# A change to a kernel

A Trainium2 kernel in raw Bass. Each change is traced through the code before it is run; then its result is given, and at the end why.

## The inputs

From the reference program:

~~~python
D_MODEL = 1024
BATCH = 1
SEQ = 256
DEPTH = 2
CHUNK = 64
N_MIXERS = 2
N_SB_LAYERS = (DEPTH + 1) // 2
N_RG_LAYERS = DEPTH // 2
SB_HEADS = 16
SB_HEAD_DIM = D_MODEL // SB_HEADS
Q_BLOCK = 128
RG_WIDTH = D_MODEL
RG_BLOCKS = 16
RG_BLOCK_DIM = RG_WIDTH // RG_BLOCKS
RG_CONV = 4
RG_C = 8.0
D_FF = 4 * D_MODEL
EPS = 1e-6
DEPTH_2 = 1
N_META = 16
CONV_CH = 512
CONV_KERNEL = 31
RWKV_WIDTH = 512
RWKV_HEAD = 64
RWKV_HEADS = RWKV_WIDTH // RWKV_HEAD
RANK_W = 64
RANK_A = 64
RANK_G = 128
N_BRANCH = 2
SHIFT_TOTAL = 3 * RWKV_WIDTH + RANK_W + RANK_A + RANK_G
IN_SPLITS = [CONV_CH, 2 * CONV_CH, 2 * CONV_CH + SHIFT_TOTAL]
IN_TOTAL = 2 * CONV_CH + SHIFT_TOTAL + N_BRANCH * D_MODEL
RWKV_SPLITS = [RWKV_WIDTH, 2 * RWKV_WIDTH, 3 * RWKV_WIDTH, 3 * RWKV_WIDTH + RANK_W, 3 * RWKV_WIDTH + RANK_W + RANK_A]
PEER_HEADS = 8
PEER_NKEYS = 128
PEER_EXPERTS = PEER_NKEYS * PEER_NKEYS
PEER_DHALF = 128
PEER_TOPK = 16
TOK_BLOCK = 256
RMS_EPS = 1e-6
LN_EPS = 1e-5
GN_EPS = 64e-5
def setup_inputs(seed=0):
    out = dict(first_inputs(seed))
    for name, value in second_inputs(seed + 1).items():
        if name != "x":
            out[name + "_2"] = value
    return out
def setup_inputs(seed=0):
    import zlib
    import numpy as np
    out = dict(_drawn_inputs(seed))
    spreads = {}
    factors = {'rg_conv_b': 2.675,
     'rg_b_a': 53.542,
     'rg_b_x': 25.585,
     'g_mix_2': 3.629,
     'conv_b_2': 28.884,
     'conv_ln_g_2': 40.568,
     'conv_ln_b_2': 43.136,
     'w_up_2': 6.665,
     'k_k_2': 18.789,
     'k_a_2': 3.194,
     'gn_g_2': 49.368,
     'gn_b_2': 47.184,
     'g_ffn_2': 25.792,
     'g_final_2': 31.603}
    for name, (base, spread) in spreads.items():
        noise = np.random.default_rng([zlib.crc32(name.encode()), seed]).standard_normal(out[name].shape)
        drawn = base * np.exp(spread * noise) if base else spread * noise
        out[name] = __import__('jax').numpy.asarray(drawn.astype(out[name].dtype))
    for name, factor in factors.items():
        out[name] = (out[name] * factor).astype(out[name].dtype)
    return out
~~~

## The kernel

This version passes the check below. Parts that the changes do not touch are left out, as marked.

~~~python
import math
import concourse.bass as bass
from concourse import mybir
from contextlib import ExitStack
F32 = mybir.dt.float32
U32 = mybir.dt.uint32
ALU = mybir.AluOpType
ACT = mybir.ActivationFunctionType
AX = mybir.AxisListType
P = 128
D = 1024
KT = D // P
SEQ = 256
META = 16
TOK = META + SEQ
FF = 4 * D
HEADS = 16
HD = 64
CONV = 4
CK = 31
RW = 512
RT = RW // P
RH = RW // HD
CH = 64
NCH = 5
WT = NCH * CH
PADC = CH - META
ZT = 14
PH = 8
NK = 128
TOPK = 16
SEL = PH * TOPK
EPS, LN_EPS, GN_EPS = 1e-6, 1e-5, 64e-5
DECAY = -math.exp(-0.5)
LEVELS = 6
RING = 4
SLOT = 2048
BANKS = 8
GR = 16
NEG = -3.0e38
N_ROW_DMAS = 27
class Plan:
    def __init__(self):
        self.n, self.at, self.uses = 0, {}, [0] * BANKS
    def add(self, name, bank=None):
        b = self.n % BANKS if bank is None else bank
        self.n += 1
        self.at[name] = (self.n, b, self.uses[b])
        self.uses[b] += 1
    def loop(self, name, rounds, banks, more=0):
        self.at[name] = (self.n, list(banks), [self.uses[b] for b in banks])
        self.n += rounds * (len(banks) + more)
        for b in banks:
            self.uses[b] += rounds
def make_plan():
    plan = Plan()
    plan.add("par")
    for kt in range(KT):
        plan.add(f"xT{kt}")
    plan.add("ms0")
    for m in range(KT):
        plan.add(f"q{m}")
    for m in range(KT):
        plan.add(f"k{m}")
    for j in range(4):
        for tt in range(2):
# ... lines 67 to 104 left out
    for tt in range(3):
        for s in range(3):
            plan.add(f"nat{s}_{tt}")
    for tt in range(3):
# ... lines 109 to 112 left out
        for tt in range(3):
            plan.add(f"Y{lv}_{tt}")
        for tt in range(3):
# ... lines 116 to 118 left out
    for tt in range(3):
# ... lines 120 to 143 left out
    plan.add("ms6")
    for m in range(4):
        plan.add(f"key{m}")
    for m in range(2 * PH):
        plan.add(f"pq{m}")
    for tt in range(2):
        for m in range(4):
            plan.add(f"sc{tt}_{m}")
        for m in range(2):
            plan.add(f"xn{tt}_{m}")
        for m in range(2):
            plan.add(f"hn{tt}_{m}")
    return plan
SLOTS = {}
# ... lines 158 to 161 left out
    SLOTS[_name] = _at
    _at += _count
N_SLOTS = _at
RS_AT = {0: 1, 1: 2, 2: 3, 3: 4, 4: 5, 5: 6, "gn": 7, "ln": 8, 6: 9}
H_AT = {0: 0, 1: 1, 2: 2, 3: 3, 5: 4, 6: 5}
def make_release(plan):
    rel = {}
    def of(phase, *last_groups):
        for j, name in enumerate(last_groups):
            rel[SLOTS[phase] + j] = plan.at[name][0]
# ... lines 172 to 189 left out
def build(nc, x, norm_mix, norm_mlp, mlp_w1, mlp_w2, sb_w_qkv, sb_w_o, rg_w_in, rg_conv_w,
# ... lines 191 to 195 left out
    with ctx:
        def sb(name, shape, dt=F32):
            return ctx.enter_context(nc.sbuf_tensor(name, shape, dt))
        def sem(name):
            return ctx.enter_context(nc.semaphore(name))
        plan = make_plan()
        release = make_release(plan)
        bank = [ctx.enter_context(nc.psum_tensor(f"bank{b}", [P, 512], F32)) for b in range(BANKS)]
        wring = sb("wring", [P, RING, SLOT])
        xT = sb("xT", [P, KT, TOK])
# ... lines 206 to 209 left out
        par = sb("par", [P, 320])
# ... lines 211 to 230 left out
        ARENA = 30000
        arena = sb("arena", [P, ARENA])
        def area(at, *shape):
            size = math.prod(shape)
            assert at + size <= ARENA, (at, shape)
            flat = arena[:, at:at + size]
            if len(shape) == 1:
                return flat
            if len(shape) == 2:
                return flat.rearrange("p (a b) -> p a b", b=shape[1])
            return flat.rearrange("p (a b c) -> p a b c", b=shape[1], c=shape[2])
        xnat = area(0, 2, D)
        metanat = area(2048, D)
        rows = area(3072, 3, P)
# ... lines 245 to 253 left out
        U = area(0, RT, CK - 1 + TOK)
# ... lines 255 to 262 left out
        Nm, NT, X, XT, Y, MT = (area(10296 + 1536 * j, 3, RH, CH) for j in range(6))
# ... lines 264 to 266 left out
        GAB = area(10296, 2 * KT, SEQ)
# ... lines 268 to 270 left out
        keyT, pq = area(0, 2 * PH, NK), area(2048, 2 * PH, SEQ)
        hnat, fnat = area(6144, 2, D), area(8192, 2, D)
        sc, sc2 = area(10240, 2 * PH, NK), area(12288, 2 * PH, NK)
        cand, cand2 = area(14336, PH, TOPK * TOPK), area(16384, PH, TOPK * TOPK)
        oh = cand2.rearrange("p h n -> p (h n)").rearrange("p (s k) -> p s k", k=TOPK)
        topv, topf = area(18432, 2 * PH, TOPK), area(18688, 2 * PH, TOPK)
        bv, rowf, colf, i1f, i2f = (area(18944 + 128 * j, PH, TOPK) for j in range(5))
        psm = area(19608, PH)
        gsel, dots, coef = (area(19620 + 256 * j, 2, SEL) for j in range(3))
        dot16 = area(20388, GR)
        coef16 = area(20404, GR)
        fsq = area(20420, 4)
        gfin = area(12288, D)
        yacc = area(10240, D)
        junk = area(11264, D)
        g_arena = area(21800, GR // 2, D)
        io16 = sb("io16", [P, TOPK])
        topi = sb("topi", [P, 2 * PH, TOPK], U32)
        bi = sb("bi", [P, PH, TOPK], U32)
        bt = sb("bt", [P, PH, TOPK], U32)
        eidx = sb("eidx", [P, 2, SEL], U32)
        eix = [sb(f"eix{h}", [P, GR], U32) for h in range(2)]
        def grow(j):
            if j < 8:
                return wring[:, j // 2, (j % 2) * D:(j % 2 + 1) * D]
            return g_arena[:, j - 8, :]
        consts_built, pool_chain, act_chain, dve_chain = map(sem, (
            "consts_built", "pool_chain", "act_chain", "dve_chain"))
        x_loaded, rows_loaded, bd_loaded, updown_loaded, gfin_loaded = map(sem, (
            "x_loaded", "rows_loaded", "bd_loaded", "updown_loaded", "gfin_loaded"))
        w_loaded = [sem(f"w_loaded{j}") for j in range(RING)]
        group_done = sem("group_done")
        bank_free = [sem(f"bank_free{b}") for b in range(BANKS)]
        x_ready, sq_ready, mean_ready, rs_ready, h_ready = map(sem, (
            "x_ready", "sq_ready", "mean_ready", "rs_ready", "h_ready"))
# ... lines 306 to 313 left out
            "mt_ready", "yc_ready", "st_ready", "owk_ready", "osq_ready"))
        cy_ready, csq_ready, cin_ready, cin_sig, yb_in, mix_ready = map(sem, (
            "cy_ready", "csq_ready", "cin_ready", "cin_sig", "yb_in", "mix_ready"))
        sc_ready, io_ready, eidx_ready, gsel_ready, gsel_exp = map(sem, (
            "sc_ready", "io_ready", "eidx_ready", "gsel_ready", "gsel_exp"))
        row_loaded = [sem(f"row_loaded{j}") for j in range(GR)]
        rows_free, eix_copied, slot_seen, dot_saved, coef_copied, dots_ready, gelu_ready = map(sem, (
            "rows_free", "eix_copied", "slot_seen", "dot_saved", "coef_copied", "dots_ready", "gelu_ready"))
        y_ready2, fsum_ready, fin_ready, out_written = map(sem, (
            "y_ready2", "fsum_ready", "fin_ready", "out_written"))
        def norm_cols(j):
            return slice(0, TOK) if j == 5 else slice(META, TOK)
        real = slice(META, TOK)
        block = ctx.enter_context(nc.Block())
        def wait_group(eng, name):
            n, b, _ = plan.at[name]
            eng.wait_ge(group_done, n)
            return bank[b]
        def free(name):
            return bank_free[plan.at[name][1]]
        def wait_out(eng, *names):
            for name in names:
                _, b, used = plan.at[name]
                eng.wait_ge(bank_free[b], used + 1)
        @block.sync
        def _(sp_):
            def load(s, src, kt, cols):
                if s >= RING:
                    sp_.wait_ge(group_done, release[s - RING])
                dst = wring[:, s % RING, 0:kt * cols].rearrange("p (k n) -> p k n", n=cols)
                sp_.dma_start(dst, src).then_inc(w_loaded[s % RING], 16)
            def load_columns(name, w, c0, count):
                for j in range(count):
                    load(SLOTS[name] + j,
                         w.rearrange("(k p) n -> p k n", p=P)[:, :, c0 + 256 * j:c0 + 256 * (j + 1)], KT, 256)
            def loop_up(layer):
                s0, n0 = SLOTS[f"up{layer}"], plan.at[f"up{layer}"][0]
                w = mlp_w1[layer].rearrange("(k p) (r n) -> p k r n", p=P, n=256)
                with sp_.Fori(0, 4, 1) as i:
                    for j in range(4):
                        sp_.wait_ge(group_done, i * 8 + (n0 - 8 + 2 * (j + 1)))
                        sp_.dma_start(wring[:, (s0 + j) % RING, :].rearrange("p (k n) -> p k n", n=256),
                                      w[:, :, i * 4 + j, :]).then_inc(w_loaded[(s0 + j) % RING], 16)
            def loop_down(layer):
                s0, n0 = SLOTS[f"down{layer}"], plan.at[f"down{layer}"][0]
                w = mlp_w2[layer].rearrange("(q k p) (r n) -> q p k r n", p=P, k=KT, n=256)
                with sp_.Fori(0, 4, 1) as i:
                    for j in range(4):
                        sp_.wait_ge(group_done, i * 5 + (n0 - 5 + (j + 1 if j < 3 else 5)))
                        sp_.dma_start(wring[:, (s0 + j) % RING, :].rearrange("p (k n) -> p k n", n=256),
                                      w[j][:, :, i, :]).then_inc(w_loaded[(s0 + j) % RING], 16)
# ... lines 365 to 391 left out
            def link(ins):
                chain[0] += 1
                ins.then_inc(pool_chain, 1)
                pool.wait_ge(pool_chain, chain[0])
            g = nc.gpsimd
            def keep(t, pattern, base, mult, fill=0.0):
                link(g.affine_select(out=t, in_=t, compare_op=ALU.is_ge, fill=fill, base=base,
                                     pattern=pattern, channel_multiplier=mult))
# ... lines 400 to 415 left out
            def diagonal(dst, make):
                make()
                link(g.tensor_copy(dst[0:CH], mtmp[0:CH, 0:CH]))
                link(g.tensor_copy(dst[CH:P], mtmp[CH:P, CH:P]))
            def tri(step, base, mult):
                def make():
                    link(g.memset(mtmp, 1.0))
                    keep(mtmp, [[step, P]], base, mult)
                return make
# ... lines 425 to 433 left out
                def block_ts():
                    link(g.memset(mtmp, 1.0))
                    m4 = mtmp.rearrange("p (m h j) -> p m h j", h=2, j=b)
                    keep(m4, [[-2 * b, nb], [-P, 2], [0, b]], -b, 1)
                    keep(m4, [[2 * b, nb], [0, 2], [0, b]], 2 * b - 1, -1)
                def block_st():
                    link(g.memset(mtmp, 1.0))
                    m4 = mtmp.rearrange("p (m h j) -> p m h j", h=2, j=b)
                    keep(m4, [[-2 * b, nb], [P, 2], [0, b]], -P, 1)
                    keep(m4, [[2 * b, nb], [0, 2], [0, b]], b - 1, -1)
# ... lines 444 to 480 left out
        def _(act):
            chain = [0]
            a = nc.scalar
            def link(ins):
                chain[0] += 1
                ins.then_inc(act_chain, 1)
                act.wait_ge(act_chain, chain[0])
            act.dma_start(xnat, x[0].rearrange("(t p) n -> p t n", p=P)).then_inc(x_loaded, 16)
            act.dma_start(metanat[0:META, :], meta_tokens).then_inc(x_loaded, 16)
            def row(t, at, v, r):
                act.dma_start(rows[at:at + r, t, :], v.rearrange("(r p) -> r p", p=P)).then_inc(rows_loaded, 16)
            for v, src in enumerate((norm_mix[0], norm_mix[1], norm_mlp[0], norm_mlp[1], norm_final)):
                row(0, v * KT, src, KT)
# ... lines 494 to 497 left out
            act.dma_start(rows[0:CK * RT, 1, :],
                          conv_w[0].rearrange("t (r p) -> (t r) p", p=P)).then_inc(rows_loaded, 16)
            for v, src in enumerate((conv_b[0], conv_ln_g[0], conv_ln_b[0], w0[0], a0[0], k_k[0], k_a[0],
                                     r_k[0].rearrange("h n -> (h n)"), gn_g[0], gn_b[0])):
                row(2, v * RT, src, RT)
            row(2, 10 * RT, mu_shift[0], ZT)
            def norm(j):
                c = norm_cols(j)
                for kt in range(KT):
                    act.wait_ge(x_ready, KT * j + kt + 1)
                    a.activation(sq[:, kt, c], xT[:, kt, c], ACT.Square).then_inc(sq_ready, 1)
                act.wait_ge(mean_ready, j + 1)
                n = c.stop - c.start
                a.activation(rs[:, 0:n], rtmp[:, 0:n], ACT.Sqrt).then_inc(rs_ready, 1)
            norm(0)
            for m in range(KT):
                pb = wait_group(act, f"q{m}")
                a.activation(qT[:, m, :], pb[:, 0:SEQ], ACT.Copy, scale=HD ** -0.5).then_inc(free(f"q{m}"), 1)
            for i in range(HEADS + 1):
                if i < HEADS:
                    pb = wait_group(act, f"z{i}")
                    if i >= 2:
# ... lines 520 to 524 left out
                if i >= 1:
# ... lines 526 to 532 left out
                    a.activation(wexp[:, h % 2, :], bank[plan.at[f"z{h}"][1]][:, 0:384],
                                 ACT.Exp).then_inc(free(f"z{h}"), 1)
            norm(1)
            wait_out(act, "par")
            lam = par[:, 12 * KT:13 * KT]
            link(a.activation(lamc[:, 0, :], lam, ACT.Abs))
# ... lines 539 to 626 left out
            for m in range(2 * PH):
                pb = wait_group(act, f"pq{m}")
                a.activation(pq[:, m, :], pb[:, 0:SEQ], ACT.Copy).then_inc(free(f"pq{m}"), 1)
            for tt in range(2):
                for dst, nm in ((fnat, "xn"), (hnat, "hn")):
                    for m in range(2):
                        pb = wait_group(act, f"{nm}{tt}_{m}")
                        a.activation(dst[:, tt, 512 * m:512 * (m + 1)], pb[:, :], ACT.Copy).then_inc(free(f"{nm}{tt}_{m}"), 1)
                act.wait_ge(sc_ready, tt + 1)
                act.wait_ge(gsel_ready, 2 * tt + 1)
                g3 = gsel[:, tt, :]
                a.activation(g3, g3, ACT.Exp).then_inc(gsel_exp, 1)
            act.wait_ge(gsel_ready, 4)
            act.dma_start(gfin, g_final.partition_broadcast(P)).then_inc(gfin_loaded, 16)
            for tt in range(2):
                act.wait_ge(dots_ready, tt + 1)
                a.activation(coef[:, tt, :], dots[:, tt, :], ACT.Gelu).then_inc(gelu_ready, 1)
                act.wait_ge(y_ready2, 2 * tt + 1)
                a.activation(junk, yacc, ACT.Square, accum_out=fsq[:, 0:1]).then_inc(fsum_ready, 1)
                act.wait_ge(y_ready2, 2 * tt + 2)
                a.activation(fsq[:, 2:3], fsq[:, 1:2], ACT.Sqrt).then_inc(fsum_ready, 1)
        @block.vector
        def _(dve):
            chain = [0]
            v = nc.vector
            def link(ins):
                chain[0] += 1
                ins.then_inc(dve_chain, 1)
                dve.wait_ge(dve_chain, chain[0])
            def mark(ins):
                chain[0] += 1
                ins.then_inc(dve_chain, 1)
            def settle():
                dve.wait_ge(dve_chain, chain[0])
            def pc(i, m):
                return par[:, i * KT + m:i * KT + m + 1]
            def pr(i, m):
                return par[:, 256 + RT * i + m:257 + RT * i + m]
            def norm(j, gain, dst=hT):
                c = norm_cols(j)
                n = c.stop - c.start
                pb = wait_group(dve, f"ms{j}")
                link(v.tensor_scalar(rtmp[:, 0:n], pb[:, 0:n], EPS, None, ALU.add))
                link(v.reciprocal(rtmp[:, 0:n], rtmp[:, 0:n]))
                dve.sem_inc(free(f"ms{j}"), 1)
                dve.sem_inc(mean_ready, 1)
                dve.wait_ge(rs_ready, RS_AT[j])
                for kt in range(KT):
                    ins = v.scalar_tensor_tensor(dst[:, kt, c], xT[:, kt, c], pc(gain, kt), rs[:, 0:n],
                                                 ALU.mult, ALU.mult)
                    ins.then_inc(h_ready if dst is hT else x_ready, 1)
            def residual(names):
                for kt, name in enumerate(names):
                    pb = wait_group(dve, name)
                    link(v.tensor_tensor(xT[:, kt, real], xT[:, kt, real], pb[:, 0:SEQ], ALU.add))
                    dve.sem_inc(free(name), 1)
                    dve.sem_inc(x_ready, 1)
            pb = wait_group(dve, "par")
            mark(v.tensor_copy(par[:, 0:15 * KT], pb[:, 0:15 * KT]))
            mark(v.tensor_copy(par[:, 128:128 + CK * RT], pb[:, 128:128 + CK * RT]))
            mark(v.tensor_copy(par[:, 256:256 + 10 * RT + ZT], pb[:, 256:256 + 10 * RT + ZT]))
            settle()
            dve.sem_inc(free("par"), 1)
            for kt in range(KT):
                pb = wait_group(dve, f"xT{kt}")
                link(v.tensor_copy(xT[:, kt, :], pb[:, 0:TOK]))
                dve.sem_inc(free(f"xT{kt}"), 1)
                dve.sem_inc(x_ready, 1)
            norm(0, 0)
            for m in range(KT):
                pb = wait_group(dve, f"k{m}")
# ... lines 698 to 839 left out
            def chunks(t):
                return t.rearrange("p m (c j) -> p (m c) j", j=CH)
# ... lines 842 to 859 left out
            def block_of(dst, src, which, tt):
                n = CH if tt == 0 else P
                return v.tensor_tensor(dst[0:n, tt], src[0:n, tt],
                                       lvl[0:n, which, :].unsqueeze(1).broadcast_to([n, RH, CH]), ALU.mult)
# ... lines 864 to 981 left out
                pb = wait_group(dve, f"key{m}")
                v.tensor_copy(keyT[:, 4 * m:4 * m + 4, :].rearrange("p a n -> p (a n)"),
                              pb[:, :]).then_inc(free(f"key{m}"), 1)
            for tt in range(2):
                for m in range(4):
                    pb = wait_group(dve, f"sc{tt}_{m}")
                    link(v.tensor_copy(sc[:, 4 * m:4 * m + 4, :].rearrange("p a n -> p (a n)"), pb[:, :]))
                    dve.sem_inc(free(f"sc{tt}_{m}"), 1)
                dve.sem_inc(sc_ready, 1)
                def top16(vals, idx, src, rest, n):
                    for a_ in range(n):
                        mark(v.max(vals[:, a_, 0:8], src[:, a_, :]))
                    settle()
                    for a_ in range(n):
                        mark(v.max_index(idx[:, a_, 0:8], vals[:, a_, 0:8], src[:, a_, :]))
                        mark(v.match_replace(rest[:, a_, :], vals[:, a_, 0:8], src[:, a_, :], NEG))
                    settle()
                    for a_ in range(n):
                        mark(v.max(vals[:, a_, 8:16], rest[:, a_, :]))
                    settle()
                    for a_ in range(n):
                        mark(v.max_index(idx[:, a_, 8:16], vals[:, a_, 8:16], rest[:, a_, :]))
                    settle()
                top16(topv, topi, sc, sc2, 2 * PH)
                link(v.tensor_copy(topf, topi[:]))
                tv = topv.rearrange("p (h c) k -> p h c k", c=2)
                for h in range(PH):
                    mark(v.tensor_tensor(cand[:, h, :].rearrange("p (i j) -> p i j", j=TOPK),
                                         tv[:, h, 0, :].unsqueeze(2).broadcast_to([P, TOPK, TOPK]),
                                         tv[:, h, 1, :].unsqueeze(1).broadcast_to([P, TOPK, TOPK]), ALU.add))
                settle()
                top16(bv, bi, cand, cand2, PH)
                link(v.tensor_scalar(bt[:], bi[:], 4, None, ALU.logical_shift_right))
                link(v.tensor_copy(rowf, bt[:]))
                link(v.tensor_scalar(bt[:], bi[:], TOPK - 1, None, ALU.bitwise_and))
                link(v.tensor_copy(colf, bt[:]))
                if tt == 0:
                    dve.wait_ge(io_ready, 1)
                tf = topf.rearrange("p (h c) k -> p h c k", c=2)
                for src, half, dst in ((rowf, 0, i1f), (colf, 1, i2f)):
                    link(v.tensor_tensor(oh, src.rearrange("p h s -> p (h s)").unsqueeze(2).broadcast_to([P, SEL, TOPK]),
                                         io16[:].unsqueeze(1).broadcast_to([P, SEL, TOPK]), ALU.is_equal))
                    for h in range(PH):
                        o_ = oh[:, TOPK * h:TOPK * (h + 1), :]
                        mark(v.tensor_tensor(o_, o_, tf[:, h, half, :].unsqueeze(1).broadcast_to([P, TOPK, TOPK]),
                                             ALU.mult))
                    settle()
                    link(v.tensor_reduce(dst.rearrange("p h s -> p (h s)"), oh, AX.X, ALU.add))
                link(v.scalar_tensor_tensor(i1f.rearrange("p h s -> p (h s)"), i1f.rearrange("p h s -> p (h s)"),
                                            float(NK), i2f.rearrange("p h s -> p (h s)"), ALU.mult, ALU.add))
                link(v.tensor_copy(eidx[:, tt, :], i1f.rearrange("p h s -> p (h s)")))
                dve.sem_inc(eidx_ready, 1)
                g3 = gsel[:, tt, :].rearrange("p (h s) -> p h s", s=TOPK)
                link(v.tensor_tensor(g3, bv, bv[:, :, 0:1].broadcast_to([P, PH, TOPK]), ALU.subtract))
                dve.sem_inc(gsel_ready, 1)
                dve.wait_ge(gsel_exp, tt + 1)
                link(v.tensor_reduce(psm, g3, AX.X, ALU.add))
                link(v.reciprocal(psm, psm))
                link(v.tensor_tensor(g3, g3, psm.unsqueeze(2).broadcast_to([P, PH, TOPK]), ALU.mult))
                dve.sem_inc(gsel_ready, 1)
            dve.sem_inc(rows_free, GR)
            for tt in range(2):
                first = 2 * tt * (SEL // GR)
                wait_out(dve, *[f"{nm}{tt}_{m}" for nm in ("xn", "hn") for m in range(2)])
                with dve.Fori(0, SEL // GR, 1) as i:
                    for j in range(GR):
                        dve.wait_ge(row_loaded[j], i * 16 + 16 * (first + 1))
                        v.tensor_tensor_reduce(out=junk, in0=grow(j), in1=fnat[:, tt, :], scale=1.0, scalar=0.0,
                                               op0=ALU.mult, op1=ALU.add,
                                               accum_out=dot16[:, j:j + 1]).then_inc(rows_free, 1)
                        dve.wait_ge(rows_free, i * GR + (GR * (first + 1) + j + 1))
                    v.tensor_copy(dots[:, tt, bass.ds(i * GR, GR)], dot16).then_inc(dot_saved, 1)
                    dve.wait_ge(dot_saved, i + (SEL // GR * tt + 1))
                dve.sem_inc(dots_ready, 1)
                dve.wait_ge(gelu_ready, tt + 1)
                link(v.tensor_tensor(coef[:, tt, :], coef[:, tt, :], gsel[:, tt, :], ALU.mult))
                if tt:
                    dve.wait_ge(out_written, 16 * tt)
                link(v.tensor_copy(yacc, hnat[:, tt, :]))
                first += SEL // GR
                with dve.Fori(0, SEL // GR, 1) as i:
                    v.tensor_copy(coef16, coef[:, tt, bass.ds(i * GR, GR)]).then_inc(coef_copied, 1)
                    dve.wait_ge(coef_copied, i + (SEL // GR * tt + 1))
                    for j in range(GR):
                        dve.wait_ge(row_loaded[j], i * 16 + 16 * (first + 1))
                        v.scalar_tensor_tensor(yacc, grow(j), coef16[:, j:j + 1], yacc, ALU.mult,
                                               ALU.add).then_inc(rows_free, 1)
                        dve.wait_ge(rows_free, i * GR + (GR * (first + 1) + j + 1))
                dve.sem_inc(y_ready2, 1)
                dve.wait_ge(fsum_ready, 2 * tt + 1)
# ... lines 1072 to 1079 left out
        def _(pe):
            mm = nc.tensor.matmul
            def open_bank(name):
                _, b, used = plan.at[name]
                if used:
                    pe.wait_ge(bank_free[b], used)
                return bank[b]
            def transposed(dst, src, n):
                return nc.tensor.transpose(dst, src, ident[0:n, 0:n])
            pe.wait_ge(consts_built, 1)
            pe.wait_ge(rows_loaded, 16 * N_ROW_DMAS)
            pb = open_bank("par")
            transposed(pb[:, 0:15 * KT], rows[0:15 * KT, 0, :], 15 * KT)
            transposed(pb[:, 128:128 + CK * RT], rows[0:CK * RT, 1, :], CK * RT)
            transposed(pb[:, 256:256 + 10 * RT + ZT], rows[0:10 * RT + ZT, 2, :],
                       10 * RT + ZT).then_inc(group_done, 1)
            pe.wait_ge(x_loaded, 32)
            for kt in range(KT):
                pb = open_bank(f"xT{kt}")
                cols = slice(kt * P, (kt + 1) * P)
                transposed(pb[:, 0:META], metanat[0:META, cols], META)
                for tt in range(2):
                    last = transposed(pb[:, META + tt * P:META + (tt + 1) * P], xnat[:, tt, cols], P)
                last.then_inc(group_done, 1)
            def norm(j):
                c = norm_cols(j)
                pb = open_bank(f"ms{j}")
                for kt in range(KT):
                    pe.wait_ge(sq_ready, KT * j + kt + 1)
                    last = mm(pb[:, 0:c.stop - c.start], mean_d[:], sq[:, kt, c], start=kt == 0, stop=kt == KT - 1)
                last.then_inc(group_done, 1)
            def slot(s, cols=256):
                pe.wait_ge(w_loaded[s % RING], 16 * (s // RING + 1))
                return wring[:, s % RING, :].rearrange("p (k n) -> p k n", n=cols)
            def project(names, s0, moving, kts, cols=256, ready=None):
                per = cols // P
                for g_, name in enumerate(names):
                    if g_ % per == 0:
                        w = slot(s0 + g_ // per, cols)
                    pb = open_bank(name)
                    for kt in range(kts):
                        if g_ == 0 and ready is not None:
                            pe.wait_ge(*ready(kt))
                        r = moving(kt)
                        last = mm(pb[:, 0:r.shape[-1]], w[:, kt, (g_ % per) * P:(g_ % per + 1) * P], r,
                                  start=kt == 0, stop=kt == kts - 1)
                    last.then_inc(group_done, 1)
            def h_real(kt):
                return hT[:, kt, real]
            def h_all(kt):
                return hT[:, kt, :]
            def h_wait(j):
                return lambda kt: (h_ready, KT * H_AT[j] + kt + 1)
            norm(0)
            project([f"q{m}" for m in range(KT)], SLOTS["qkv"], h_real, KT, ready=h_wait(0))
            project([f"k{m}" for m in range(KT)], SLOTS["qkv"] + 4, h_real, KT)
            for j in range(4):
# ... lines 1137 to 1223 left out
            def one(name, lhsT, rhs):
                pb = open_bank(name)
                mm(pb[:, 0:rhs.shape[-1]], lhsT, rhs, start=True, stop=True).then_inc(group_done, 1)
# ... lines 1227 to 1249 left out
            def head(t, h, c):
                return t[HD * (h % 2):HD * (h % 2 + 1), h // 2, CH * c:CH * (c + 1)]
            def chunks_of(tt):
                return [0] if tt == 0 else [2 * tt - 1, 2 * tt]
# ... lines 1254 to 1263 left out
            def per_chunk(name, left, right, tt):
                pb = open_bank(name)
                for half in range(len(chunks_of(tt))):
                    r_ = slice(CH * half, CH * (half + 1))
                    for h in range(RH):
                        last = mm(pb[r_, CH * h:CH * (h + 1)], left[r_, tt, h, :], right[r_, tt, h, :],
                                  start=True, stop=True)
                last.then_inc(group_done, 1)
# ... lines 1272 to 1349 left out
                for j in range(4):
                    last = transposed(pb[:, j * P:(j + 1) * P], w[:, 4 * m + j, :], P)
                last.then_inc(group_done, 1)
            project([f"pq{m}" for m in range(2 * PH)], SLOTS["w_q"], h_real, KT, ready=h_wait(6))
            wait_out(pe, *[f"key{m}" for m in range(4)])
            wait_out(pe, *[f"pq{m}" for m in range(2 * PH)])
            for tt in range(2):
                for m in range(4):
                    pb = open_bank(f"sc{tt}_{m}")
                    for j in range(4):
                        last = mm(pb[:, j * P:(j + 1) * P], pq[:, 4 * m + j, tt * P:(tt + 1) * P],
                                  keyT[:, 4 * m + j, :], start=True, stop=True)
                    last.then_inc(group_done, 1)
                for name, src in (("xn", hT), ("hn", xT)):
                    for m in range(2):
                        pb = open_bank(f"{name}{tt}_{m}")
# ... lines 1366 to 1369 left out
_INS = ['x', 'norm_mix', 'norm_mlp', 'mlp_w1', 'mlp_w2', 'sb_w_qkv', 'sb_w_o', 'rg_w_in', 'rg_conv_w',
# ... lines 1371 to 1375 left out
def kernel(**inputs):
# ... lines 1377 to 1382 left out
    for name in _INS:
        a = _np.ascontiguousarray(inputs[name])
        arrays[f"in_{name}_dram"] = a
        args.append(nc.dram_tensor(f"in_{name}_dram", a.shape, _mybir.dt.from_np(a.dtype), kind="ExternalInput").ap())
    shape = (1, SEQ, D)
    args.append(nc.dram_tensor("out_0_dram", shape, _mybir.dt.float32, kind="ExternalOutput").ap())
# ... lines 1389 to 1392 left out
~~~

## The check

Each version is built for the chip and then run in the instruction-level simulator with its race detector on. The run must end, and the outputs must be finite and agree with the reference within bounds. A version can fail by a data race, a semaphore race, a deadlock, NaN or inf, wrong values, a read of memory that it has not written, or a refusal by the build. The simulator fills memory that was never written with NaN and refuses most reads of bytes that still belong to an earlier tile.

## Change 1, to the kernel above

~~~diff
--- before.py
+++ after.py
@@ -54,9 +54,9 @@
             self.uses[b] += rounds
 def make_plan():
     plan = Plan()
-    plan.add("par")
     for kt in range(KT):
         plan.add(f"xT{kt}")
+    plan.add("par")
     plan.add("ms0")
     for m in range(KT):
         plan.add(f"q{m}")
@@ -144,11 +144,14 @@
     plan.add("ms6")
     for m in range(4):
         plan.add(f"key{m}")
-    for m in range(2 * PH):
-        plan.add(f"pq{m}")
+    for m in range(5):
+        for j in range(4 * m, min(4 * m + 4, 2 * PH)):
+            plan.add(f"pq{j}")
+        if m:
+            plan.add(f"sc0_{m - 1}")
     for tt in range(2):
-        for m in range(4):
-            plan.add(f"sc{tt}_{m}")
+        for m in range(4 if tt else 0):
+            plan.add(f"sc1_{m}")
         for m in range(2):
             plan.add(f"xn{tt}_{m}")
         for m in range(2):
@@ -282,12 +285,12 @@
         fsq = area(20420, 4)
         gfin = area(12288, D)
         yacc = area(10240, D)
-        junk = area(11264, D)
+        junk = area(20424, D)
         g_arena = area(21800, GR // 2, D)
         io16 = sb("io16", [P, TOPK])
         topi = sb("topi", [P, 2 * PH, TOPK], U32)
         bi = sb("bi", [P, PH, TOPK], U32)
-        bt = sb("bt", [P, PH, TOPK], U32)
+        bt, bt2 = sb("bt", [P, PH, TOPK], U32), sb("bt2", [P, PH, TOPK], U32)
         eidx = sb("eidx", [P, 2, SEL], U32)
         eix = [sb(f"eix{h}", [P, GR], U32) for h in range(2)]
         def grow(j):
@@ -314,8 +317,8 @@
             "mt_ready", "yc_ready", "st_ready", "owk_ready", "osq_ready"))
         cy_ready, csq_ready, cin_ready, cin_sig, yb_in, mix_ready = map(sem, (
             "cy_ready", "csq_ready", "cin_ready", "cin_sig", "yb_in", "mix_ready"))
-        sc_ready, io_ready, eidx_ready, gsel_ready, gsel_exp = map(sem, (
-            "sc_ready", "io_ready", "eidx_ready", "gsel_ready", "gsel_exp"))
+        io_ready, eidx_ready, gsel_ready, gsel_exp = map(sem, (
+            "io_ready", "eidx_ready", "gsel_ready", "gsel_exp"))
         row_loaded = [sem(f"row_loaded{j}") for j in range(GR)]
         rows_free, eix_copied, slot_seen, dot_saved, coef_copied, dots_ready, gelu_ready = map(sem, (
             "rows_free", "eix_copied", "slot_seen", "dot_saved", "coef_copied", "dots_ready", "gelu_ready"))
@@ -513,6 +516,7 @@
             for m in range(KT):
                 pb = wait_group(act, f"q{m}")
                 a.activation(qT[:, m, :], pb[:, 0:SEQ], ACT.Copy, scale=HD ** -0.5).then_inc(free(f"q{m}"), 1)
+            a.preload_act_table_set("natural_log_exp_and_others")
             for i in range(HEADS + 1):
                 if i < HEADS:
                     pb = wait_group(act, f"z{i}")
@@ -632,11 +636,12 @@
                     for m in range(2):
                         pb = wait_group(act, f"{nm}{tt}_{m}")
                         a.activation(dst[:, tt, 512 * m:512 * (m + 1)], pb[:, :], ACT.Copy).then_inc(free(f"{nm}{tt}_{m}"), 1)
-                act.wait_ge(sc_ready, tt + 1)
-                act.wait_ge(gsel_ready, 2 * tt + 1)
-                g3 = gsel[:, tt, :]
-                a.activation(g3, g3, ACT.Exp).then_inc(gsel_exp, 1)
-            act.wait_ge(gsel_ready, 4)
+            for tt in range(2):
+                for m in range(4):
+                    act.wait_ge(gsel_ready, 4 * tt + m + 1)
+                    g3 = gsel[:, tt, 2 * TOPK * m:2 * TOPK * (m + 1)]
+                    a.activation(g3, g3, ACT.Exp).then_inc(gsel_exp, 1)
+            act.wait_ge(eidx_ready, 2)
             act.dma_start(gfin, g_final.partition_broadcast(P)).then_inc(gfin_loaded, 16)
             for tt in range(2):
                 act.wait_ge(dots_ready, tt + 1)
@@ -681,17 +686,17 @@
                     link(v.tensor_tensor(xT[:, kt, real], xT[:, kt, real], pb[:, 0:SEQ], ALU.add))
                     dve.sem_inc(free(name), 1)
                     dve.sem_inc(x_ready, 1)
+            for kt in range(KT):
+                pb = wait_group(dve, f"xT{kt}")
+                link(v.tensor_copy(xT[:, kt, :], pb[:, 0:TOK]))
+                dve.sem_inc(free(f"xT{kt}"), 1)
+                dve.sem_inc(x_ready, 1)
             pb = wait_group(dve, "par")
             mark(v.tensor_copy(par[:, 0:15 * KT], pb[:, 0:15 * KT]))
             mark(v.tensor_copy(par[:, 128:128 + CK * RT], pb[:, 128:128 + CK * RT]))
             mark(v.tensor_copy(par[:, 256:256 + 10 * RT + ZT], pb[:, 256:256 + 10 * RT + ZT]))
             settle()
             dve.sem_inc(free("par"), 1)
-            for kt in range(KT):
-                pb = wait_group(dve, f"xT{kt}")
-                link(v.tensor_copy(xT[:, kt, :], pb[:, 0:TOK]))
-                dve.sem_inc(free(f"xT{kt}"), 1)
-                dve.sem_inc(x_ready, 1)
             norm(0, 0)
             for m in range(KT):
                 pb = wait_group(dve, f"k{m}")
@@ -982,83 +987,95 @@
                 pb = wait_group(dve, f"key{m}")
                 v.tensor_copy(keyT[:, 4 * m:4 * m + 4, :].rearrange("p a n -> p (a n)"),
                               pb[:, :]).then_inc(free(f"key{m}"), 1)
-            for tt in range(2):
-                for m in range(4):
-                    pb = wait_group(dve, f"sc{tt}_{m}")
-                    link(v.tensor_copy(sc[:, 4 * m:4 * m + 4, :].rearrange("p a n -> p (a n)"), pb[:, :]))
-                    dve.sem_inc(free(f"sc{tt}_{m}"), 1)
-                dve.sem_inc(sc_ready, 1)
-                def top16(vals, idx, src, rest, n):
-                    for a_ in range(n):
-                        mark(v.max(vals[:, a_, 0:8], src[:, a_, :]))
+            def top16(vals, idx, src, rest):
+                for r_ in range(src.shape[1]):
+                    mark(v.max(vals[:, r_, 0:8], src[:, r_, :]))
+                settle()
+                for r_ in range(src.shape[1]):
+                    mark(v.max_index(idx[:, r_, 0:8], vals[:, r_, 0:8], src[:, r_, :]))
+                    mark(v.match_replace(rest[:, r_, :], vals[:, r_, 0:8], src[:, r_, :], NEG))
+                settle()
+                for r_ in range(src.shape[1]):
+                    mark(v.max(vals[:, r_, 8:16], rest[:, r_, :]))
+                settle()
+                for r_ in range(src.shape[1]):
+                    mark(v.max_index(idx[:, r_, 8:16], vals[:, r_, 8:16], rest[:, r_, :]))
+                settle()
+            def choose(tt, m):
+                hs, hc = slice(2 * m, 2 * m + 2), slice(4 * m, 4 * m + 4)
+                pb = wait_group(dve, f"sc{tt}_{m}")
+                link(v.tensor_copy(sc[:, hc, :].rearrange("p a n -> p (a n)"), pb[:, :]))
+                dve.sem_inc(free(f"sc{tt}_{m}"), 1)
+                top16(topv[:, hc], topi[:, hc], sc[:, hc], sc2[:, hc])
+                mark(v.tensor_copy(topf[:, hc], topi[:, hc]))
+                for h in (2 * m, 2 * m + 1):
+                    mark(v.tensor_tensor(cand[:, h, :].rearrange("p (i j) -> p i j", j=TOPK),
+                                         topv[:, 2 * h, :].unsqueeze(2).broadcast_to([P, TOPK, TOPK]),
+                                         topv[:, 2 * h + 1, :].unsqueeze(1).broadcast_to([P, TOPK, TOPK]), ALU.add))
+                settle()
+                top16(bv[:, hs], bi[:, hs], cand[:, hs], cand2[:, hs])
+                g3 = gsel[:, tt, :].rearrange("p (h s) -> p h s", s=TOPK)[:, hs]
+                link(v.tensor_tensor(g3, bv[:, hs], bv[:, hs, 0:1].broadcast_to([P, 2, TOPK]), ALU.subtract))
+                dve.sem_inc(gsel_ready, 1)
+                mark(v.tensor_scalar(bt[:, hs], bi[:, hs], 4, None, ALU.logical_shift_right))
+                mark(v.tensor_scalar(bt2[:, hs], bi[:, hs], TOPK - 1, None, ALU.bitwise_and))
+                settle()
+                mark(v.tensor_copy(rowf[:, hs], bt[:, hs]))
+                mark(v.tensor_copy(colf[:, hs], bt2[:, hs]))
+                settle()
+                n = 2 * TOPK
+                for src, half, dst in ((rowf, 0, i1f), (colf, 1, i2f)):
+                    o_ = oh[:, n * m:n * (m + 1), :]
+                    link(v.tensor_tensor(o_, src[:, hs].rearrange("p h s -> p (h s)").unsqueeze(2).broadcast_to([P, n, TOPK]),
+                                         io16[:].unsqueeze(1).broadcast_to([P, n, TOPK]), ALU.is_equal))
+                    for h in range(2):
+                        oo = o_[:, TOPK * h:TOPK * (h + 1), :]
+                        mark(v.tensor_tensor(oo, oo, topf[:, 4 * m + 2 * h + half, :].unsqueeze(1).broadcast_to(
+                            [P, TOPK, TOPK]), ALU.mult))
                     settle()
-                    for a_ in range(n):
-                        mark(v.max_index(idx[:, a_, 0:8], vals[:, a_, 0:8], src[:, a_, :]))
-                        mark(v.match_replace(rest[:, a_, :], vals[:, a_, 0:8], src[:, a_, :], NEG))
-                    settle()
-                    for a_ in range(n):
-                        mark(v.max(vals[:, a_, 8:16], rest[:, a_, :]))
-                    settle()
-                    for a_ in range(n):
-                        mark(v.max_index(idx[:, a_, 8:16], vals[:, a_, 8:16], rest[:, a_, :]))
-                    settle()
-                top16(topv, topi, sc, sc2, 2 * PH)
-                link(v.tensor_copy(topf, topi[:]))
-                tv = topv.rearrange("p (h c) k -> p h c k", c=2)
-                for h in range(PH):
-                    mark(v.tensor_tensor(cand[:, h, :].rearrange("p (i j) -> p i j", j=TOPK),
-                                         tv[:, h, 0, :].unsqueeze(2).broadcast_to([P, TOPK, TOPK]),
-                                         tv[:, h, 1, :].unsqueeze(1).broadcast_to([P, TOPK, TOPK]), ALU.add))
-                settle()
-                top16(bv, bi, cand, cand2, PH)
-                link(v.tensor_scalar(bt[:], bi[:], 4, None, ALU.logical_shift_right))
-                link(v.tensor_copy(rowf, bt[:]))
-                link(v.tensor_scalar(bt[:], bi[:], TOPK - 1, None, ALU.bitwise_and))
-                link(v.tensor_copy(colf, bt[:]))
-                if tt == 0:
-                    dve.wait_ge(io_ready, 1)
-                tf = topf.rearrange("p (h c) k -> p h c k", c=2)
-                for src, half, dst in ((rowf, 0, i1f), (colf, 1, i2f)):
-                    link(v.tensor_tensor(oh, src.rearrange("p h s -> p (h s)").unsqueeze(2).broadcast_to([P, SEL, TOPK]),
-                                         io16[:].unsqueeze(1).broadcast_to([P, SEL, TOPK]), ALU.is_equal))
-                    for h in range(PH):
-                        o_ = oh[:, TOPK * h:TOPK * (h + 1), :]
-                        mark(v.tensor_tensor(o_, o_, tf[:, h, half, :].unsqueeze(1).broadcast_to([P, TOPK, TOPK]),
-                                             ALU.mult))
-                    settle()
-                    link(v.tensor_reduce(dst.rearrange("p h s -> p (h s)"), oh, AX.X, ALU.add))
-                link(v.scalar_tensor_tensor(i1f.rearrange("p h s -> p (h s)"), i1f.rearrange("p h s -> p (h s)"),
-                                            float(NK), i2f.rearrange("p h s -> p (h s)"), ALU.mult, ALU.add))
-                link(v.tensor_copy(eidx[:, tt, :], i1f.rearrange("p h s -> p (h s)")))
-                dve.sem_inc(eidx_ready, 1)
+                    link(v.tensor_reduce(dst[:, hs].rearrange("p h s -> p (h s)"), o_, AX.X, ALU.add))
+                i1, i2 = (t[:, hs].rearrange("p h s -> p (h s)") for t in (i1f, i2f))
+                link(v.scalar_tensor_tensor(i1, i1, float(NK), i2, ALU.mult, ALU.add))
+                link(v.tensor_copy(eidx[:, tt, n * m:n * (m + 1)], i1))
+            def share(tt):
                 g3 = gsel[:, tt, :].rearrange("p (h s) -> p h s", s=TOPK)
-                link(v.tensor_tensor(g3, bv, bv[:, :, 0:1].broadcast_to([P, PH, TOPK]), ALU.subtract))
-                dve.sem_inc(gsel_ready, 1)
-                dve.wait_ge(gsel_exp, tt + 1)
+                dve.wait_ge(gsel_exp, 4 * (tt + 1))
                 link(v.tensor_reduce(psm, g3, AX.X, ALU.add))
                 link(v.reciprocal(psm, psm))
                 link(v.tensor_tensor(g3, g3, psm.unsqueeze(2).broadcast_to([P, PH, TOPK]), ALU.mult))
-                dve.sem_inc(gsel_ready, 1)
+            dve.wait_ge(io_ready, 1)
+            for m in range(4):
+                choose(0, m)
             dve.sem_inc(rows_free, GR)
-            for tt in range(2):
-                first = 2 * tt * (SEL // GR)
-                wait_out(dve, *[f"{nm}{tt}_{m}" for nm in ("xn", "hn") for m in range(2)])
-                with dve.Fori(0, SEL // GR, 1) as i:
+            dve.sem_inc(eidx_ready, 1)
+            def dot_rounds(tt, r0, count):
+                first = 2 * tt * (SEL // GR) + r0
+                with dve.Fori(0, count, 1) as i:
                     for j in range(GR):
                         dve.wait_ge(row_loaded[j], i * 16 + 16 * (first + 1))
                         v.tensor_tensor_reduce(out=junk, in0=grow(j), in1=fnat[:, tt, :], scale=1.0, scalar=0.0,
                                                op0=ALU.mult, op1=ALU.add,
                                                accum_out=dot16[:, j:j + 1]).then_inc(rows_free, 1)
                         dve.wait_ge(rows_free, i * GR + (GR * (first + 1) + j + 1))
-                    v.tensor_copy(dots[:, tt, bass.ds(i * GR, GR)], dot16).then_inc(dot_saved, 1)
-                    dve.wait_ge(dot_saved, i + (SEL // GR * tt + 1))
+                    v.tensor_copy(dots[:, tt, bass.ds(i * GR + r0 * GR, GR)], dot16).then_inc(dot_saved, 1)
+                    dve.wait_ge(dot_saved, i + (SEL // GR * tt + r0 + 1))
+            for tt in range(2):
+                wait_out(dve, *[f"{nm}{tt}_{m}" for nm in ("xn", "hn") for m in range(2)])
+                if tt == 0:
+                    for m in range(4):
+                        dot_rounds(0, 2 * m, 2)
+                        choose(1, m)
+                    dve.sem_inc(eidx_ready, 1)
+                else:
+                    dot_rounds(1, 0, SEL // GR)
                 dve.sem_inc(dots_ready, 1)
+                share(tt)
                 dve.wait_ge(gelu_ready, tt + 1)
                 link(v.tensor_tensor(coef[:, tt, :], coef[:, tt, :], gsel[:, tt, :], ALU.mult))
                 if tt:
                     dve.wait_ge(out_written, 16 * tt)
                 link(v.tensor_copy(yacc, hnat[:, tt, :]))
-                first += SEL // GR
+                first = (2 * tt + 1) * (SEL // GR)
                 with dve.Fori(0, SEL // GR, 1) as i:
                     v.tensor_copy(coef16, coef[:, tt, bass.ds(i * GR, GR)]).then_inc(coef_copied, 1)
                     dve.wait_ge(coef_copied, i + (SEL // GR * tt + 1))
@@ -1087,12 +1104,6 @@
             def transposed(dst, src, n):
                 return nc.tensor.transpose(dst, src, ident[0:n, 0:n])
             pe.wait_ge(consts_built, 1)
-            pe.wait_ge(rows_loaded, 16 * N_ROW_DMAS)
-            pb = open_bank("par")
-            transposed(pb[:, 0:15 * KT], rows[0:15 * KT, 0, :], 15 * KT)
-            transposed(pb[:, 128:128 + CK * RT], rows[0:CK * RT, 1, :], CK * RT)
-            transposed(pb[:, 256:256 + 10 * RT + ZT], rows[0:10 * RT + ZT, 2, :],
-                       10 * RT + ZT).then_inc(group_done, 1)
             pe.wait_ge(x_loaded, 32)
             for kt in range(KT):
                 pb = open_bank(f"xT{kt}")
@@ -1101,6 +1112,12 @@
                 for tt in range(2):
                     last = transposed(pb[:, META + tt * P:META + (tt + 1) * P], xnat[:, tt, cols], P)
                 last.then_inc(group_done, 1)
+            pe.wait_ge(rows_loaded, 16 * N_ROW_DMAS)
+            pb = open_bank("par")
+            transposed(pb[:, 0:15 * KT], rows[0:15 * KT, 0, :], 15 * KT)
+            transposed(pb[:, 128:128 + CK * RT], rows[0:CK * RT, 1, :], CK * RT)
+            transposed(pb[:, 256:256 + 10 * RT + ZT], rows[0:10 * RT + ZT, 2, :],
+                       10 * RT + ZT).then_inc(group_done, 1)
             def norm(j):
                 c = norm_cols(j)
                 pb = open_bank(f"ms{j}")
@@ -1350,16 +1367,23 @@
                 for j in range(4):
                     last = transposed(pb[:, j * P:(j + 1) * P], w[:, 4 * m + j, :], P)
                 last.then_inc(group_done, 1)
-            project([f"pq{m}" for m in range(2 * PH)], SLOTS["w_q"], h_real, KT, ready=h_wait(6))
             wait_out(pe, *[f"key{m}" for m in range(4)])
-            wait_out(pe, *[f"pq{m}" for m in range(2 * PH)])
+            def scores(tt, m):
+                pb = open_bank(f"sc{tt}_{m}")
+                wait_out(pe, *[f"pq{j}" for j in range(4 * m, 4 * m + 4)])
+                for j in range(4):
+                    last = mm(pb[:, j * P:(j + 1) * P], pq[:, 4 * m + j, tt * P:(tt + 1) * P],
+                              keyT[:, 4 * m + j, :], start=True, stop=True)
+                last.then_inc(group_done, 1)
+            for m in range(5):
+                if m < 4:
+                    project([f"pq{j}" for j in range(4 * m, 4 * m + 4)], SLOTS["w_q"] + 2 * m, h_real, KT,
+                            ready=h_wait(6) if m == 0 else None)
+                if m:
+                    scores(0, m - 1)
             for tt in range(2):
-                for m in range(4):
-                    pb = open_bank(f"sc{tt}_{m}")
-                    for j in range(4):
-                        last = mm(pb[:, j * P:(j + 1) * P], pq[:, 4 * m + j, tt * P:(tt + 1) * P],
-                                  keyT[:, 4 * m + j, :], start=True, stop=True)
-                    last.then_inc(group_done, 1)
+                for m in range(4 if tt else 0):
+                    scores(1, m)
                 for name, src in (("xn", hT), ("hn", xT)):
                     for m in range(2):
                         pb = open_bank(f"{name}{tt}_{m}")
~~~

### Trace

1. Hunks in order.
   - `plan.add("par")` moves after the `xT` groups.
   - `pq` and `sc0` are interleaved in the plan.
   - `junk` moves to arena 20424, and `bt2` is new.
   - `sc_ready` is removed.
   - ACT gains `preload_act_table_set`. Its Exp is split into quarters, run after all the `xn`/`hn` copies. The `gfin` DMA now waits on `eidx_ready` 2.
   - DVE copies `xT` before `par`. Its selection becomes `choose(tt, m)` plus `share(tt)`, with `choose(1, m)` between `dot_rounds`.
   - PE moves the `par` transposes and interleaves `scores` with `project`.

2. Does moving `par` break a bank count? Now xT0..xT7 take groups 1..8 on banks 0..7. `par` is group 9 on bank 0 with used 1, and `ms0` is group 10 on bank 1. The old order also gave bank 0 two uses before `ms0`, so later numbers stay put, `n0` of the loops included. PE at `par` waits `bank_free[0]` >= 1, which DVE gives after xT0. DVE reads xT0..7 and then waits for group 9, the same order as PE. ACT's `wait_out(act, "par")` becomes bank 0 >= 2. That is met only once `par` is freed, since the second use opens after the first free.

3. Who needs `par` early? DVE `norm(0, 0)` reads `pc(0, kt)` after `settle()`. ACT's first norm reads only `xT` and `rtmp`. The rows area (3072..3455) is read by PE before `ms0`, so anything gated by a q group comes later. Where `sq` lies is left out.

4. Plan against PE for the tail. Take key0 as position c.
   - pq0-3 are c+4..7, pq4-7 c+8..11, sc0_0 c+12, pq8-11 c+13..16, sc0_1 c+17.
   - pq12-15 are c+18..21, sc0_2 c+22, sc0_3 c+23, xn0/hn0 c+24..27.
   - sc1 is c+28..31, xn1/hn1 c+32..35.
   - PE's trip m=0 projects pq0-3, m=1 projects pq4-7 then scores(0,0), and m=4 only scores(0,3). The plan's m=4 has `range(16, 16)`, which is empty. The orders are equal.

5. Could the bank waits form a cycle? sc0_0 needs pq0 freed (ACT). sc1_3 at c+31 needs sc0_3, which DVE frees at the head of `choose(0, 3)`. xn1_0 at c+32 needs xn0_0, freed by ACT. ACT is inside its copies until hn1, but `choose(0, m)` waits only on groups and `io_ready`, never on Exp. DVE's first wait on ACT here is `wait_out` for xn0/hn0, and ACT supplies those before it blocks on anything DVE owes later. No cycle appears.

6. Operands of `scores`: `wait_out` on pq4m..4m+3 covers `pq`, and `wait_out` on the keys precedes every score. Weight slots: `SLOTS["w_q"] + 2 * m` with two groups per slot of 256 columns gives pairs 0-1, 2-3, 4-5, 6-7. `h_wait(6)` on m=0 covers all eight kt for later trips. Release values come from names through `plan.at`; the lines naming `w_q` are left out.

7. Gathered rows overwrite `wring` slots. Are the weights still being read? `rows_free` gets GR after `choose(0, 3)`, which waited for sc0_3, issued after pq15. The Trainium skill's TensorE page says matmuls complete in program order, so the weights have been read.

8. `choose` by hand, m=1: hs = 2..3, hc = 4..7. `top16` settles between max, max_index/match_replace, second max and second index. `cand` for h=2 reads `topv` 4 and 5, matching the old `(h c)` split. `topf` index 4m+2h+half = 4..7 is also equal. `topf` is marked and then settled before its use. `oh[:, 32:64, :]` is floats 512..1023 of `cand2`, the same range as `cand2[:, 2:4]`, so slices of different m never meet. `bt` and `bt2` are settled before `rowf` and `colf`. The is_equal is linked, the multiplies are settled and the reduce is linked. The Trainium skill's VectorE page warns that DRAIN does not make a same-engine read-after-write safe; every dependent pair here has a wait. `eidx` quarters 0, 32, 64, 96 fill 128.

9. Exp counts: `gsel_ready` is 1..4 from tt=0 and 5..8 from tt=1, and ACT waits 4tt+m+1. The slice `2*TOPK*m` is 32m, equal to heads 2m, 2m+1. `share(0)` waits `gsel_exp` 4 and `share(1)` waits 8. ACT's queue is FIFO, so the first four increments belong to tt=0. `gsel[:, 0]` is normalised after its Exp and before the multiply into `coef`.

10. Loop counts: `dot_rounds(0, 0, 2)` has first 0 and waits `row_loaded` 16, 32, then `rows_free` 17 upward over the initial 16. `dot_rounds(0, 6, 2)` has first 6: row waits 112 and 128, and `dot_saved` 7, 8. The dots slice starts at 96 and 112. tt=1 has first 16 and `dot_saved` 9..16. Accumulation takes first 8 and 24. All are contiguous.

11. Arena: `fsq` ends at 20424, new `junk` is 20424..21447, `g_arena` begins at 21800. Old `junk` lay on `sc` (10240..12287), which `choose(1, m)` now rewrites between dots; the new place avoids that. ACT's Square writes `junk` after `y_ready2` 2tt+1, and DVE waits `fsum_ready` 2tt+1 before the next dots. `gfin` is 12288..13311 inside `sc2`; `eidx_ready` 2 follows the linked end of `choose(1, 3)`. `yacc` on `sc` is written by DVE after that too.

12. Does removing `sc_ready` expose anything? It gated only the Exp on `gsel`, and `gsel_ready` already follows the subtract that writes it. ACT writes `fnat[:, 1]` while DVE reads `fnat[:, 0]`: disjoint.

13. The gather engine: `eidx_ready` 2 now arrives after eight tt=0 dot rounds. If that engine waited for 2 before its first row, DVE would hang at `row_loaded` 16. Its waits are in left-out lines, so this stays open. The two-step counter fits a wait per tt. Its tt=0 reads touch `eidx[:, 0]`, complete before value 1, and `choose(1, m)` writes only `eidx[:, 1]`.

14. Build items: `bt2` adds 512 bytes per partition, and the total cannot be formed. `preload_act_table_set` names a set the Trainium skill lists as holding exp and ln. It touches no tensor and only costs time if another set is wanted, since a load precedes each activation that needs one. Whether the builder accepts the call is not shown.

15. Weighing: no printed line gives a race, a miscount or a stale read. The riskiest new access is the `sc`/`sc2` rewrite by `choose(1, m)` beside the dot rounds and the `gfin` DMA. It is closed by `junk = area(20424, D)` and `act.wait_ge(eidx_ready, 2)`. The leftover risks are the unseen gather waits (a hang) and the preload call (a refusal). The forecast is a pass.

Verdict before the run: it passes the check (chance of passing: 80 in 100).

### Result

The version passed the check.

## Why change 1 passed

A near version deadlocked:

~~~text
DeadlockException: Deadlock detected!
simulate(): machine quiescent with 44 timeline(s) still parked — deadlock:
  core 0 I-2230: parked on SemWait { wait: SyncWait { sync_type: semaphore, id: 113, ant_name: Some("group_done"), wait_mode: sem_ge_imm, wait_value: Some(432), wait_reg: None }, receive_overhead_ns: 8 }
  core 0 I-367: parked on SemWait { wait: SyncWait { sync_type: semaphore, id: 189, ant_name: Some("fin_ready"), wait_mode: sem_ge_imm, wait_value: Some(1), wait_reg: None }, receive_overhead_ns: 0 }
[cut]
~~~

From that version to this one:

~~~diff
--- before.py
+++ after.py
@@ -1038,8 +1038,10 @@
                 link(v.scalar_tensor_tensor(i1, i1, float(NK), i2, ALU.mult, ALU.add))
                 link(v.tensor_copy(eidx[:, tt, n * m:n * (m + 1)], i1))
-                dve.wait_ge(gsel_exp, 4 * tt + m + 1)
-                link(v.tensor_reduce(psm[:, hs], g3, AX.X, ALU.add))
-                link(v.reciprocal(psm[:, hs], psm[:, hs]))
-                link(v.tensor_tensor(g3, g3, psm[:, hs].unsqueeze(2).broadcast_to([P, 2, TOPK]), ALU.mult))
+            def share(tt):
+                g3 = gsel[:, tt, :].rearrange("p (h s) -> p h s", s=TOPK)
+                dve.wait_ge(gsel_exp, 4 * (tt + 1))
+                link(v.tensor_reduce(psm, g3, AX.X, ALU.add))
+                link(v.reciprocal(psm, psm))
+                link(v.tensor_tensor(g3, g3, psm.unsqueeze(2).broadcast_to([P, PH, TOPK]), ALU.mult))
             dve.wait_ge(io_ready, 1)
             for m in range(4):
@@ -1068,4 +1070,5 @@
                     dot_rounds(1, 0, SEL // GR)
                 dve.sem_inc(dots_ready, 1)
+                share(tt)
                 dve.wait_ge(gelu_ready, tt + 1)
                 link(v.tensor_tensor(coef[:, tt, :], coef[:, tt, :], gsel[:, tt, :], ALU.mult))
~~~

The riskiest place is the cross-engine order in the selection tail. ACT runs every `ACT.Exp` only after all `xn` and `hn` copies, those of tt=1 included. So DVE must not wait on `gsel_exp` while PE still needs a bank that DVE has to free.

The near version waited `dve.wait_ge(gsel_exp, 4 * tt + m + 1)` inside `choose`. In `choose(0, 0)` only sc0_0 has been freed. With key0 at c, sc0_1 is c+17 and xn0_1 is c+25, eight later, so both use one bank. PE cannot open xn0_1, ACT waits for that group, and DVE waits for an Exp that ACT reaches only after hn1. The parked wait on `group_done` 432 is likely ACT's for xn0_1; the message names neither engine nor group. `fin_ready` 1 is downstream.

In this version `choose` has no wait on ACT, so sc0_1 and the later score banks are freed. The wait moved to `share(tt)`, after `dve.sem_inc(dots_ready, 1)`. `choose(1, 3)` has then freed its bank, and ACT can finish its copies and eight Exps. The normalisation still precedes the multiply into `coef`. The rule comes from the code: `open_bank` waits for the bank's previous user, and each engine's stream is in order.

On a chip. No chip run of this version is shown, and a pass in the simulator leaves that open.

The trace in hindsight. The forecast was right. Step 5 decided it: `choose(0, m)` waits only on groups and `io_ready`, and DVE's first wait on ACT in the tail needs only the xn0 and hn0 copies. It did not list the tightest pair, sc0_1 at c+17 and xn0_1 at c+25, but its reason covers it. Step 9's count of 4 and 8 for `share` also holds. The pass settles step 13's doubt about the unseen gather waits and step 14's about the build accepting `preload_act_table_set`, as far as build and simulator go. Steps 3, 6 and 13 rested partly on left-out lines.

To carry over. When a selection loop is split into pieces that both free PSUM banks and wait on another engine, place the other engine's answer in its own program order. Then check that no bank needed to reach that answer is still held by the waiting engine.
